# A change to a kernel

A Trainium2 kernel in raw Bass. Each change is traced through the code before it is run; then its result is given, and at the end why.

## The inputs

From the reference program:

~~~python
D_MODEL = 1024
BATCH = 1
SEQ = 128
DEPTH = 2
DEC_BATCH = 1
DEC_SEQ = 256
PAST_LEN = 128
GRID_W = 64
NA_HEADS = 8
NA_HEAD_DIM = 64
NA_WIDTH = NA_HEADS * NA_HEAD_DIM
WIN_R = 8
WIN_C = 16
NA_QB = WIN_C
NA_KBW = 2 * WIN_C
CTX_QBLOCK = 128
NEG_INF = -1e30
RET_HEADS = 4
RET_DK = 64
RET_DV = 128
RET_QK_WIDTH = RET_HEADS * RET_DK
RET_V_WIDTH = RET_HEADS * RET_DV
RET_CHUNK = 64
RET_GN_EPS = 1e-5
ROPE_BASE = 10000.0
RWKV_HEADS = 8
RWKV_N = 64
RWKV_WIDTH = RWKV_HEADS * RWKV_N
RWKV_LORA_W = 64
RWKV_LORA_A = 64
RWKV_LORA_G = 128
RWKV_DECAY_SCALE = 0.606531
RWKV_GN_EPS = 64e-5
RWKV_SIZES = (RWKV_WIDTH, RWKV_WIDTH, RWKV_WIDTH, RWKV_LORA_W, RWKV_LORA_W, RWKV_LORA_A, RWKV_LORA_A, RWKV_LORA_G)
RWKV_SHIFT_WIDTH = 3 * RWKV_WIDTH + 2 * RWKV_LORA_W + 2 * RWKV_LORA_A + RWKV_LORA_G
N_BRANCH = 3
BRANCH_WIDTH = 512
P_IN = 3 * NA_WIDTH + 2 * RET_QK_WIDTH + 2 * RET_V_WIDTH + RWKV_SHIFT_WIDTH + N_BRANCH * D_MODEL
PEER_HEADS = 8
PEER_NKEYS = 128
~~~

The reference program's inputs, by name, type and shape:

~~~text
x_prompt: float32 [1, 128, 1024]
x_sample: float32 [1, 256, 1024]
cache_na_k: float32 [1, 2, 8, 128, 64]
cache_na_v: float32 [1, 2, 8, 128, 64]
state_ret: float32 [1, 2, 2, 4, 64, 128]
state_rwkv: float32 [1, 2, 2, 8, 64, 64]
c: float32 [1, 1024]
c_ctx: float32 [1024]
w_mod: float32 [2, 1024, 6144]
b_mod: float32 [2, 6144]
w_in: float32 [2, 1024, 8064]
na_rpb: float32 [2, 8, 15, 31]
ret_decay_logit: float32 [2, 2, 4]
ret_gn_w: float32 [2, 512]
ret_gn_b: float32 [2, 512]
rwkv_mu: float32 [2, 1920]
rwkv_w0: float32 [2, 2, 512]
rwkv_w_up: float32 [2, 2, 64, 512]
rwkv_a0: float32 [2, 2, 512]
rwkv_a_up: float32 [2, 2, 64, 512]
rwkv_g_up: float32 [2, 128, 512]
rwkv_k_k: float32 [2, 512]
rwkv_k_a: float32 [2, 512]
rwkv_r_k: float32 [2, 8, 64]
rwkv_gn_w: float32 [2, 512]
rwkv_gn_b: float32 [2, 512]
w_br: float32 [2, 3, 512, 1024]
w_out: float32 [2, 1024, 1024]
ln_a_g: float32 [2, 1024]
ln_a_b: float32 [2, 1024]
ln_f_g: float32 [2, 1024]
ln_f_b: float32 [2, 1024]
peer_wq: float32 [2, 1024, 1024]
peer_keys: float32 [2, 8, 2, 128, 64]
peer_u: float32 [2, 16384, 1024]
peer_v: float32 [2, 16384, 1024]
~~~

## The kernel

This version passes the check below. Parts that the changes do not touch are left out, as marked.

~~~python
from contextlib import ExitStack
import numpy as np
import concourse.bass as bass
from concourse import mybir
ALU = mybir.AluOpType
ACT = mybir.ActivationFunctionType
F32 = mybir.dt.float32
U32 = mybir.dt.uint32
BF16 = mybir.dt.bfloat16
X_AXIS = mybir.AxisListType.X
P = 128
D = 1024
# ... lines 13 to 50 left out
    parts["iota"] = np.tile(np.arange(TOPK), (P, 1))
    parts["headsum"] = (p[:, None] // 64 == p[None, :] // 64)
    d = p % 64
    half, within = d // 32, d % 32
    first = within < 16
    partner = np.where(first, p + 16, p - 16)
    swap = np.zeros((P, P))
    swap[partner, p] = np.where(first, -1.0, 1.0)
    parts["swap"] = swap
    pos = np.arange(256)
    freqs = (1.0 / (10000.0 ** (np.arange(16, dtype=np.float32) / np.float32(16)))).astype(np.float32)
    axis_pos = np.where(half[:, None] == 0, pos[None] // GRID_W, pos[None] % GRID_W).astype(np.float32)
    ang = (axis_pos * freqs[within % 16][:, None]).astype(np.float32)
    parts["cos"] = np.cos(ang)
    parts["sin"] = np.sin(ang)
    cq, ck = p % GRID_W, np.arange(GRID_W)
    start = np.clip(cq - WIN_C // 2, 0, GRID_W - WIN_C)
    rel = ck[None] - start[:, None]
    parts["window"] = np.where((rel >= 0) & (rel < WIN_C), 0.0, -1e30)
    diff = (p[None, :] - p[:, None]).astype(np.float32)
    parts["dist"] = np.abs(diff)
    parts["tri_f"] = diff >= 0
    parts["tri_b"] = diff <= 0
    parts["far_f"] = P + diff
    parts["far_b"] = P - diff
    parts["age_f"] = np.tile(pos + 1.0, (P, 1))
    parts["age_b"] = np.tile(256.0 - pos, (P, 1))
    parts["left"] = np.stack([127.0 - p, 1.0 * p], 1)
    s = (p % C)[:, None]
    t = np.arange(C)[None]
    parts["before"] = np.concatenate([s < t, s > t], 1)
    parts["upto"] = np.concatenate([s <= t, s >= t], 1)
    lv = []
    for j in range(LEVELS):
        b = 1 << j
        same = (s // (2 * b)) == (t // (2 * b))
        lv += [same & (s // b % 2 == 0) & (t // b % 2 == 1), same & (s // b % 2 == 1) & (t // b % 2 == 0)]
    parts["levels"] = np.concatenate(lv, 1)
    parts["carry"] = np.tile((np.arange(256) % C != 0), (P, 1))
    parts["eye64"] = np.tile(np.eye(C), (2, 1))
    parts["eye"] = p[:, None] % 32 == np.arange(32)[None]
    parts["reverse"] = (p[:, None] // 64 == p[None, :] // 64) & (p[:, None] % 64 == 63 - p[None, :] % 64)
    where, cols, n = {}, [], 0
    for k, v in parts.items():
        cols.append(np.asarray(v, np.float32))
        where[k] = slice(n, n + v.shape[1])
        n += v.shape[1]
    return np.ascontiguousarray(np.concatenate(cols, 1)), where
CONSTS, WHERE = shape_constants()
TILES = {"p": 1, "s": 2}
FIRST = {"p": 0, "s": 1}
def per_mix(tag):
    nt = TILES[tag]
    p, s = int(tag == "p"), int(tag == "s")
    steps = 2 * nt
    n = {"normed": 2 * nt, "norm_T": 4 * nt, "h_ready": 4 * nt, "proj": NZ, "z_act": (NZ + 1) // 2, "z_dve": NZ // 2,
         "bias_in": 16 * 33 * s, "bias_turned": 2 * s, "bias_ready": 2 * s, "na_in": 32 * s, "na_T": 2 * p + 3 * s,
         "na_tok": 2 * p + 3 * s, "na_out": 4, "stored": 112 * p, "decay_in": 144 * p, "ret_in": 64 * s, "ret_swap": s,
         "ret_T": 2, "ret_tok": 2, "ret_kleft": p, "ret_qdec": s, "ret_head": 6 * s, "ret_o": nt, "ret_S": 2 * p,
         "ret_states": 2 * p, "ret_normed": nt, "ret_oT": nt, "ret_exp": 2, "ret_affine": nt,
         "rw_tanh_root": 2, "rw_shift": 15, "rw_in": 48, "rw_state_in": 64 * s, "rw_state": steps + s, "rw_out": p,
         "rw_vtok": 1 if p else 2}
    for name in ("na_scores", "na_biased", "na_max", "na_exp", "na_prob", "na_turned", "na_PT", "na_values"):
        n[name] = HN * nt
    for name in ("ret_rope", "ret_scores", "ret_att", "ret_ln", "ret_lg", "ret_sig", "ret_done", "rw_norm", "rw_ready", "rw_gl", "rw_turn", "rw_O", "rw_OT", "rw_bonus", "rw_gate", "rw_affine",
                 "rw_done"):
        n[name] = 1
    for name in ("rw_sq", "rw_sums", "rw_sig", "rw_lora", "rw_L", "rw_exp", "rw_prep", "keys_turned", "keys_act"):
        n[name] = 2
    for name, each in (("rw_pairs", 3), ("rw_masked", 2), ("rw_tok", 2), ("rw_M", 12), ("rw_T", 12), ("rw_XY", 12),
                       ("rw_Tc", 10), ("rw_XYp", 10), ("rw_rhs", 1), ("rw_rhsc", 1), ("rw_alpha", 2), ("rw_alphac", 2),
                       ("rw_o", 1), ("rw_S", 1)):
        n[name] = each * steps
    for name in ("gate_spread", "gate_set"):
        n[name] = 4
    for name in ("gate_mm", "gate_act", "branch_mm", "branch_dve"):
        n[name] = 24
    for name in ("out_mm", "row_T", "hrow"):
        n[name] = 2 * nt
    n.update({"merged": 8, "ln_in": 32, "x_mid": nt, "keys_in": 16, "query_mm": 8, "query_act": 8, "score_mm": 16,
              "score_act": 16})
    units = len(UNITS[tag])
    rows = P * nt
    n.update({"chosen": units, "final_tops": units, "final_exp": units, "u_used": rows, "v_used": rows, "strip": rows // 4 * s,
              "row_gelu": rows // GROUP, "row_w": rows // GROUP, "no_T": 4 * nt * s, "w_T": 4 * nt * s,
              "peer_res": 2 * nt, "lnf_in": 32, "x_done": nt})
    return n
GROUP = 16
UNITS = {"p": [(0, 0, 2), (0, 2, 2), (0, 4, 4)], "s": [(0, 0, 2), (0, 2, 2), (0, 4, 4), (1, 0, 4), (1, 4, 4)]}
UNIT_AT = {k: [P * t + TOPK * h0 for t, h0, _ in v] for k, v in UNITS.items()}
UNIT_BY = {("p", 0): [0, 12, 30], ("s", 0): [0, 16, 40, 70, 100], ("p", 1): [0, 12, 30], ("s", 1): [0, 30, 62, 122, 182]}
LEAD = {"p": 9, "s": 0}
ROWBUF = {("p", 0): 6, ("s", 0): 8, ("p", 1): 6, ("s", 1): 16}
COUNT = {"p": per_mix("p"), "s": per_mix("s")}
MIXES = [("p", 0), ("s", 0), ("p", 1), ("s", 1)]
ROWS_STAY = {m: m == ("s", 1) for m in MIXES}
N_MOD = 12 * DEPTH
MOD_STEPS = N_MOD + 2
RIDE = {"m": {"norm": (0, 5, 1), "proj": (5, 5, 39), "ret": (5, 11, 2), "prep": (11, 14, 3), "scan": (14, 26, 12),
              "gate": (26, 26, 24), "branch": (26, 26, 12), "out": (26, 26, 8), "query": (26, 26, 16)},
        "s": {"norm": (-9, -9, 1), "proj": (-9, 50, 39), "ret": (50, 56, 2), "prep": (56, 59, 3), "scan": (59, 84, 24),
              "gate": (84, 114, 24), "branch": (114, 124, 12), "out": (124, 130, 8), "query": (130, 158, 16)},
        "p": {"norm": (0, 8, 1), "proj": (8, 130, 39), "ret": (130, 146, 2), "prep": (146, 160, 3), "scan": (160, 206, 12),
              "gate": (206, 251, 24), "branch": (251, 273, 12), "out": (273, 288, 8), "query": (288, 318, 16)}}
def build(nc, a, out):
    y_prompt, y_sample, new_na_k, new_na_v, new_state_ret, new_state_rwkv = out
    ctx = ExitStack()
    with ctx:
        def sb(name, shape, dt=F32):
            return ctx.enter_context(nc.sbuf_tensor(name, shape, dt))
        sems = {}
        def sem(name):
            if name not in sems:
                sems[name] = ctx.enter_context(nc.semaphore(name))
            return sems[name]
        const = sb("const", [P, WHERE["reverse"].start])
        X = sb("X", [P, NT, D])
        hT = sb("hT", [P, KT, T])
        gate = sb("gate", [P, 2, NSEQ, D])
        lnp = sb("lnp", [P, 2, D])
        ring = sb("ring", [P, 2, RING])
        arena = sb("arena", [P, 28416])
        modT = sb("modT", [P, DEPTH, 48, NSEQ])
        pars = sb("par", [P, DEPTH, NPAR])
        stat = sb("stat", [P, 40])
        row_stat = sb("row_stat", [P, 16])
        decl = sb("decl", [P, 48])
        small = sb("small", [P, 72])
        row_small = sb("row_small", [P, 8])
        pair = [ctx.enter_context(nc.psum_tensor(f"pair{i}", [P, D], F32)) for i in range(3)]
        ps = [v[:, 512 * c:512 * (c + 1)] for v in pair for c in range(2)]
        row_sum = ctx.enter_context(nc.psum_tensor("row_sum", [P, D], F32))
        ps += [row_sum[:, 0:512], row_sum[:, 512:D]]
        def K(name):
            return const[:, WHERE[name]]
        def area(at, n, **kw):
            v = arena[:, at:at + n]
            return v.rearrange(kw.pop("r"), **kw) if kw else v
        def before(tag, l, name):
            return l * (COUNT["p"][name] + COUNT["s"][name]) + (COUNT["p"][name] if tag == "s" else 0)
        ident = K("ident")
        block = ctx.enter_context(nc.Block())
        chain = {"dve": 0, "act": 0}
        def linker(eng, key):
            def link(ins):
                chain[key] += 1
                ins.then_inc(sem(key + "_chain"), 1)
                eng.wait_ge(sem(key + "_chain"), chain[key])
            return link
        turns = {"square_ready": 0, "root_ready": 0, "row_square": 0, "row_root": 0}
        def rsqrt(dve, link, ins, v, eps, op, asked="square_ready", given="root_ready"):
            link(ins)
            turns[asked] += 1
            nc.vector.tensor_scalar(v, v, eps, None, op).then_inc(sem(asked), 1)
            dve.wait_ge(sem(given), turns[asked])
            link(nc.vector.reciprocal(v, v))
        def act_root(act, v, asked="square_ready", given="root_ready"):
            turns[given] += 1
            act.wait_ge(sem(asked), turns[given])
            nc.scalar.activation(v, v, ACT.Sqrt).then_inc(sem(given), 1)
        def dve_layer_norm(dve, link, dst, src, st=None, **kw):
            st = stat if st is None else st
            for i in range(2):
                nc.vector.bn_stats(st[:, 6 * i:6 * i + 6], src[:, 512 * i:512 * (i + 1)]).then_inc(sem("dve_chain"), 1)
                chain["dve"] += 1
            dve.wait_ge(sem("dve_chain"), chain["dve"])
            rsqrt(dve, link, nc.vector.bn_aggr(st[:, 12:14], st[:, 0:12]), st[:, 13:14], EPS, ALU.add, **kw)
            return nc.vector.tensor_scalar(dst, src, st[:, 12:13], st[:, 13:14], ALU.subtract, ALU.mult)
# ... lines 219 to 1300 left out
                    nc.vector.tensor_tensor(part(u_G, d), scores(2 + d, 0), both("before", d), ALU.mult)
# ... lines 1302 to 1590 left out
        def experts(tag, l):
# ... lines 1592 to 1597 left out
            units, unit_at, unit_by = UNITS[tag], UNIT_AT[tag], UNIT_BY[tag, l]
            NUNIT = len(units)
# ... lines 1600 to 1607 left out
            STRIP = base + 5 * P * nt
            strip = [area(STRIP + P * b, P, r="p (g x) -> p g x", g=4) for b in range(2)]
# ... lines 1610 to 1645 left out
            def final(u):
                return fs_all[u % 2][:, 0:units[u][2], :]
# ... lines 1648 to 1673 left out
                ij = ij_all[:, :, 0:nh * TOPK]
                link(nc.vector.tensor_tensor(
                    e4, e4, tif_all[:, s, 0:nh, :].rearrange("p h (o a) -> p h o a", o=1).to_broadcast([P, nh, TOPK, TOPK]),
                    ALU.mult))
                yield
                n = TOPK // 2
                while n > 1:
                    link(nc.vector.tensor_tensor(e3[:, :, 0:n], e3[:, :, 0:n], e3[:, :, n:2 * n], ALU.add))
                    yield
                    n //= 2
                link(nc.vector.tensor_tensor(ij[:, s, :].rearrange("p (x o) -> p x o", o=1), e3[:, :, 0:1], e3[:, :, 1:2],
                                             ALU.add))
                yield
            def select_unit(dve, link, u):
                t, h0, nh = units[u]
                nx = nh * TOPK
                hs = slice(h0, h0 + nh)
                f = final(u)
                cand, tif, fp_ = cand_all[:, 0:nh, :], tif_all[:, :, 0:nh, :], fp_all[:, 0:nh, :]
                fi_, ff_, tail, ij = fi_all[:, :, 0:nx], ff_all[:, :, 0:nx], tail_all[:, 0:nx], ij_all[:, :, 0:nx]
                fmax = row_max[:, 0:nh]
                dve.wait_ge(sem("score_act"), at("score_act", 2 * (h0 + nh)))
                groups = [(s, h0 + h) for h in range(nh) for s in range(2)]
                yield from top16(link, [sc[:, h, s, t, :] for s, h in groups], [top_v[:, t, s, h, :] for s, h in groups],
                                 [top_i[:, t, s, h, :] for s, h in groups])
                nc.vector.tensor_copy(tif, top_i[:, t, :, hs, :])
                nc.vector.tensor_tensor(
                    cand[:, :, 0:FULL * TOPK].rearrange("p h (a b) -> p h a b", a=FULL),
                    top_v[:, t, 0, hs, 0:FULL].rearrange("p h (a o) -> p h a o", o=1).to_broadcast([P, nh, FULL, TOPK]),
                    top_v[:, t, 1, hs, :].rearrange("p h (o b) -> p h o b", o=1).to_broadcast([P, nh, FULL, TOPK]), ALU.add)
                yield
                link(nc.vector.tensor_tensor(cand[:, :, FULL * TOPK:NCAND], top_v[:, t, 0, hs, FULL:TOPK],
                                             top_v[:, t, 1, hs, 0:1].to_broadcast([P, nh, TOPK - FULL]), ALU.add))
                yield
                yield from top16(link, [cand[:, h, :] for h in range(nh)], [f[:, h, :] for h in range(nh)],
                                 [fp_[:, h, :] for h in range(nh)])
                link(nc.vector.tensor_copy(fmax.rearrange("p (h o) -> p h o", o=1), f[:, :, 0:1]))
                nc.vector.tensor_tensor(f, f, fmax.rearrange("p (h o) -> p h o", o=1).to_broadcast([P, nh, TOPK]),
                                        ALU.subtract).then_inc(sem("final_tops"), 1)
                yield
                fpf = fp_.rearrange("p h k -> p (h k)")
                nc.vector.tensor_scalar(fi_[:, 0, :], fpf, 4, None, ALU.logical_shift_right)
                link(nc.vector.tensor_scalar(fi_[:, 1, :], fpf, 15, None, ALU.bitwise_and))
                yield
                link(nc.vector.tensor_copy(ff_, fi_))
                yield
                link(nc.vector.scalar_tensor_tensor(tail, ff_[:, 0, :], float(FULL), ff_[:, 1, :], ALU.is_ge, ALU.mult))
                yield
                nc.vector.tensor_tensor(ff_[:, 0, :], ff_[:, 0, :], tail, ALU.add)
                link(nc.vector.tensor_tensor(ff_[:, 1, :], ff_[:, 1, :], tail, ALU.subtract))
                yield
                for s in range(2):
                    link(nc.vector.tensor_tensor(
                        eqs_all[s][:, 0:nx * TOPK].rearrange("p (x a) -> p x a", a=TOPK),
                        ff_[:, s, :].rearrange("p (x o) -> p x o", o=1).to_broadcast([P, nx, TOPK]),
                        K("iota").rearrange("p (o a) -> p o a", o=1).to_broadcast([P, nx, TOPK]),
                        ALU.is_equal))
                    yield
                for s in range(2):
                    yield from pick(link, s, nh)
                link(nc.vector.scalar_tensor_tensor(ij[:, 0, :], ij[:, 0, :], float(NKEYS), ij[:, 1, :], ALU.mult, ALU.add))
                yield
                nc.vector.tensor_scalar(row_no[t][:, TOPK * h0:TOPK * (h0 + nh)], ij[:, 0, :], float(l * NKEYS * NKEYS),
                                        None, ALU.add).then_inc(sem("chosen"), 1)
                dve.wait_ge(sem("chosen"), at("chosen", u + 1))
                yield
            def dve_softmax(dve, link, u):
                t, h0, nh = units[u]
                f = final(u)
                fsum = row_small[:, 0:nh]
                dve.wait_ge(sem("final_exp"), at("final_exp", u + 1))
                link(nc.vector.tensor_reduce(fsum, f, X_AXIS, ALU.add))
                link(nc.vector.reciprocal(fsum, fsum))
                link(nc.vector.tensor_tensor(row_g[t][:, TOPK * h0:TOPK * (h0 + nh)].rearrange("p (h k) -> p h k", h=nh), f,
                                             fsum.rearrange("p (h o) -> p h o", o=1).to_broadcast([P, nh, TOPK]), ALU.mult))
            def start_at(t, q):
                return P * t + 32 * q + 40 + 12 * t
            def strip_at(t, n):
                q, i = divmod(n, 8)
                return start_at(t, q) + 4 * i
# ... lines 1754 to 1760 stand in the diff
            FETCH = sorted([(P * t + k, 0, t, k) for t in range(nt) for k in range(P)] +
                           [(sum_at(t, m), 1, t, m) for t in range(nt) for m in range(P)])
            FETCH_NO = {f[1:]: i for i, f in enumerate(FETCH)}
            def fetched_into(b):
                return sum(len(range(b, 2 * P * TILES[m[0]], ROWBUF[m])) for m in MIXES[:nth_of(tag, l)] if b < ROWBUF[m])
            def row_here(eng, which, t, k):
                i = FETCH_NO[which, t, k]
                eng.wait_ge(sem(f"row_in{i % NB}"), 16 * (fetched_into(i % NB) + i // NB + 1))
                return rowbuf[i % NB]
            def free_at(i):
                return FETCH[i][0] + (1 if FETCH[i][1] and not ON_DVE else 0)
            def row_used(eng, i):
                _, which, t, k = FETCH[i]
                if which:
                    eng.wait_ge(sem("v_used"), at("v_used", P * t + k + 1))
                else:
                    eng.wait_ge(sem("u_used"), at("u_used", P * t + k + 1))
            def pool_rows(pool):
                for _ in range(LEAD[tag]):
                    yield
                i = 0
                for v in range(END):
                    while i < len(FETCH) and (i < NB or free_at(i - NB) <= v):
                        _, which, t, k = FETCH[i]
                        if which and not ON_DVE:
                            if k % 32 == 0:
                                pool.wait_ge(sem("no_T"), at("no_T", 4 * t + k // 32 + 1))
                            offset = row_noT[t][:, token(k):token(k) + 1]
                        else:
                            if which == 0 and P * t + k in unit_at:
                                pool.wait_ge(sem("chosen"), at("chosen", unit_at.index(P * t + k) + 1))
                            offset = row_no[t][:, k:k + 1]
                        if i >= NB:
                            row_used(pool, i - NB)
                        elif i >= OWN:
                            tile_rows_ready(pool, nt - 1)
                        pool.indirect_dma_start(rowbuf[i % NB], None, v_rows if which else u_rows,
                                                bass.IndirectOffsetOnAxis(ap=offset, axis=0))\
                            .then_inc(sem(f"row_in{i % NB}"), 16)
                        i += 1
                    if v == NROW + 2:
                        pool.wait_ge(sem("u_used"), at("u_used", NROW))
                        for dst, src in ((ln_g, "ln_f_g"), (ln_b, "ln_f_b")):
                            pool.dma_start(dst, a[src][l:l + 1, :].rearrange("o (k d) -> o k d", k=KT)
                                           .to_broadcast([P, KT, P])).then_inc(sem("lnf_in"), 16)
                    yield
            def dve_rows(dve, link):
                def weigh(c):
                    t, k = divmod(GROUP * c, P)
                    cols = slice(k, k + GROUP)
                    dve.wait_ge(sem("row_gelu"), at("row_gelu", c + 1))
                    nc.vector.tensor_tensor(row_dot[t][:, cols], row_dot[t][:, cols], row_g[t][:, cols], ALU.mult)\
                        .then_inc(sem("row_w"), 1)
                def residual(t):
                    dve.wait_ge(sem("v_used"), at("v_used", P * (t + 1)))
                    for c in range(2):
                        n = 2 * t + c
                        cols = slice(512 * c, 512 * (c + 1))
                        x = X[:, t0 + t, cols]
                        nc.vector.tensor_tensor(res_tmp[c], row_acc[c][:, :], gate[:, 1, seq, cols], ALU.mult)\
                            .then_inc(sem("peer_res"), 1)
                        dve.wait_ge(sem("peer_res"), at("peer_res", n + 1))
                        link(nc.vector.scalar_tensor_tensor(x, x, ALPHA, res_tmp[c], ALU.mult, ALU.add))
                ahead = select_unit(dve, link, 0)
                for _ in range(LEAD[tag]):
                    for _ in range(10):
                        next(ahead, None)
                    yield
                for _ in ahead:
                    pass
                u, ahead, pulls = 0, iter(()), 0
                for v in range(END):
                    if u + 1 < NUNIT and v == unit_by[u]:
                        span = unit_by[u + 1] - unit_by[u]
                        ahead = select_unit(dve, link, u + 1)
                        pulls = -(-(50 + 15 * units[u + 1][2]) // span)
                    for _ in range(pulls):
                        next(ahead, None)
                    if u + 1 < NUNIT and v == unit_by[u + 1] - 1:
                        for _ in ahead:
# ... lines 1841 to 1845 left out
                    if v < NROW:
# ... lines 1847 to 1850 left out
                        nc.vector.tensor_tensor_reduce(row, row, tile_rows(t), 1.0, 0.0, ALU.mult, ALU.add,
                                                       row_dot[t][:, k:k + 1]).then_inc(sem("u_used"), 1)
                    if v >= GROUP + 4 and v % GROUP == 4 and v // GROUP - 1 < NROW // GROUP:
                        weigh(v // GROUP - 1)
                    if ON_DVE and sum_at(0, 0) <= v <= sum_at(0, P - 1):
                        k = v - sum_at(0, 0)
                        if k % GROUP == 0:
                            dve.wait_ge(sem("row_w"), at("row_w", k // GROUP + 1))
# ... lines 1859 to 1861 left out
                        else:
                            dve.wait_ge(sem("v_used"), at("v_used", k))
                            ins = nc.vector.scalar_tensor_tensor(row_sum[:, :], row, w, row_sum[:, :], ALU.mult, ALU.add)
                        ins.then_inc(sem("v_used"), 1)
                    for t in range(nt):
                        for n in range(0 if ON_DVE else 32):
                            if v == strip_at(t, n):
                                if 32 * t + n >= 2:
                                    dve.wait_ge(sem("v_used"), at("v_used", P * t + 4 * n - 4))
                                q, i = divmod(n, 8)
                                if i == 0:
                                    dve.wait_ge(sem("w_T"), at("w_T", 4 * t + q + 1))
                                w = row_wT[t][:, 32 * q:32 * q + 32].rearrange("p (c i) -> p c i", c=4)[:, :, i:i + 1]
                                nc.vector.tensor_tensor(strip[n % 2], w.to_broadcast([P, 4, 32]),
                                                        K("eye").rearrange("p (o j) -> p o j", o=1).to_broadcast([P, 4, 32]),
                                                        ALU.mult).then_inc(sem("strip"), 1)
# ... lines 1878 to 1889 left out
            def act_rows(act):
# ... lines 1891 to 1900 left out
                for v in range(END):
                    for x in range(NUNIT):
                        if v == unit_by[x] + 2:
                            act.wait_ge(sem("final_tops"), at("final_tops", x + 1))
                            nc.scalar.activation(final(x), final(x), ACT.Exp).then_inc(sem("final_exp"), 1)
                            if not ON_DVE:
                                act.wait_ge(sem("chosen"), at("chosen", x + 1))
                            t, h0, nh = units[x]
                            for q in range(0 if ON_DVE else h0 // 2, 0 if ON_DVE else (h0 + nh) // 2):
                                quarter_turned(row_noT[t], row_no[t], q).then_inc(sem("no_T"), 1)
                    if v >= GROUP + 2 and v % GROUP == 2 and v // GROUP - 1 < NROW // GROUP:
                        c = v // GROUP - 1
                        t, k = divmod(GROUP * c, P)
                        cols = slice(k, k + GROUP)
                        act.wait_ge(sem("u_used"), at("u_used", GROUP * (c + 1)))
                        nc.scalar.activation(row_dot[t][:, cols], row_dot[t][:, cols], ACT.Gelu).then_inc(sem("row_gelu"), 1)
                    for t in range(nt):
                        for q in range(0 if ON_DVE else 4):
                            if v == start_at(t, q) - 4:
                                act.wait_ge(sem("row_w"), at("row_w", 8 * t + 2 * q + 2))
                                quarter_turned(row_wT[t], row_dot[t], q).then_inc(sem("w_T"), 1)
# ... lines 1922 to 1925 left out
            def sum_half(c, m, row):
                n, g = divmod(m, 4)
                return nc.tensor.matmul(row_acc[c][32 * g:32 * g + 32, :], strip[n % 2][:, g, :],
                                        row[:, 512 * c:512 * (c + 1)], start=(n == 0), stop=(n == 31),
                                        tile_position=(0, 32 * g))
            def pe_rows(pe):
                for _ in range(LEAD[tag]):
                    yield
                for v in range(END):
                    for t in range(nt):
                        for m in range(0 if ON_DVE else P + 1):
                            if v == (sum_at(t, m) if m < P else sum_at(t, P - 1) + 1):
                                if m == 0:
                                    pe.wait_ge(sem("peer_res"), at("peer_res", 2 * t))
                                if m < P:
                                    if m % 4 == 0:
                                        pe.wait_ge(sem("strip"), at("strip", 32 * t + m // 4 + 1))
                                    sum_half(0, m, row_here(pe, 1, t, m))
                                if m:
                                    sum_half(1, m - 1, rowbuf[FETCH_NO[1, t, m - 1] % NB]).then_inc(sem("v_used"), 1)
# ... lines 1946 to 1949 left out
        def program(key, eng, mods, link=None):
# ... lines 1951 to 1960 left out
            for tag, l in MIXES:
# ... lines 1962 to 1966 left out
                riding.update(rows=make(eng, link) if key == "dve" else make(eng), at=-LEAD[tag], end=rows["end"],
# ... lines 1968 to 2026 left out
~~~

## The check

Each version is built for the chip and then run in the instruction-level simulator with its race detector on. The run must end, and the outputs must be finite and agree with the reference within bounds. A version can fail by a data race, a semaphore race, a deadlock, NaN or inf, wrong values, a read of memory that it has not written, or a refusal by the build. The simulator fills memory that was never written with NaN and refuses most reads of bytes that still belong to an earlier tile.

## Change 1, to the kernel above

~~~diff
--- before.py
+++ after.py
@@ -1754,7 +1754,7 @@
             def token(m):
                 q, n = divmod(m, 32)
                 return 32 * q + 8 * (n % 4) + n // 4
-            ON_DVE = tag == "p"
+            ON_DVE = False
             def sum_at(t, m):
                 return m + GROUP + 8 if ON_DVE else strip_at(t, m // 4) + m % 4 + 1
             END = sum_at(nt - 1, P - 1) + 4
~~~

### Trace

1. One hunk, one line: `ON_DVE = tag == "p"` becomes `ON_DVE = False`. The p mixes ("p",0) and ("p",1) now take the s path: `sum_at`, `END`, `FETCH`, `free_at`, the pool offsets (`row_noT`), the strips, the ACT turns and `pe_rows`. Semaphores touched are `no_T`, `w_T`, `strip` and `v_used` (now incremented by PE). Memory touched is `strip[0..1]`, `row_noT`, `row_wT` and `row_acc`. `per_mix` is not altered.

2. Schedule of ("p",0), nt = 1. `start_at(0, q)` = 32q + 40, so `strip_at(0, n)` = 40 + 4n and `sum_at(0, m)` = 41 + m. Trips: m = 0 at v = 41, m = 64 at 105, m = 127 at 168. END is 172, where it was 24 + 127 + 4 = 155. For the weights, `weigh` of group 2q+1 stands at v = 32q + 36, and ACT's turn at `start_at - 4` = 32q + 36 waits for `row_w` 2q + 2. The strip at v = 32q + 40 then waits for `w_T` q + 1. The producers come in time.

3. Could the six row buffers of p hang? From v = 41 two rows are fetched per step, so a fetch depends on one about three steps back. The u row at v needs v row m = v - 44 released. `sum_half(1, m)` is issued at PE's step m + 1 = v - 43, whose strip number is (v - 43)//4, written at or before DVE step v - 3. Strip n waits for `v_used` 4n - 4, whose last half is issued at PE step 37 + 4n, ahead of DVE step 40 + 4n. No cycle shows.

4. Do the turned offsets of p cover the fetches? Units (0,0,2), (0,2,2), (0,4,4) turn quarters 0, then 1, then 2 and 3, at v = 2, 14 and 32. The v rows m = 0, 32, 64 and 96 belong to v = 41, 73, 105 and 137. That is four `no_T` increments, with waits for 1 to 4, and it closes in p,0. The bodies defining `row_noT`, `row_acc` and the arena bases are left out, so their space for p cannot be checked here.

5. Counts. `"strip": rows // 4 * s, ... "no_T": 4 * nt * s, "w_T": 4 * nt * s` give 0 for p, since s = 0 there. Actual increments in ("p",0) are now strip 32 (n = 0..31), no_T 4, w_T 4. `v_used` is `rows` = 128 in both modes and still agrees. The line defining `at` is left out. Its uses, with `before` summing COUNT over earlier mixes, show an offset plus a local number.

6. Carry this into ("s",0). `before("s", 0, "strip")` = COUNT["p"]["strip"] = 0, so PE waits for strip >= 32t + m//4 + 1 = 1 at m = 0. The semaphore already stands at 32 from p,0. The first tile's largest wait, 32, is also already met. Likewise DVE waits for w_T >= 1 to 4 with 4 already there, and the pool for no_T >= 1 to 4 with 4 there.

7. Does anything else order PE's read of `strip[0]` after DVE's write at v = 40? `row_here` waits only for the gather. With NB = 8, v row 0 is FETCH entry 42 (41 u rows at times 0..40, then u row 41). Its gather waits for entry 34, u row 34, which DVE finishes at v = 34, six steps before the strip. The `peer_res` wait is for local 0. So `sum_half(0, 0, ...)` may read `strip[0]` while DVE has yet to write it, and no printed wait joins them. The Trainium skill says the engines run in parallel and synchronise only through semaphores, so the access is unordered.

8. The other two. For `no_T`, pool's `u_used` wait follows DVE's wait for `row_gelu` at v = 20, which follows ACT's turn at v = 2; that indirect path may cover the quarter. For `w_T`, ACT writes `row_wT` at its v = 36 and DVE reads it at v = 40; the printed row code between has no DVE wait on ACT after the turn, so this is a second unordered pair. Riding work there is left out.

9. Later mixes. ("p",1) starts from COUNT p + COUNT s = 64 for strip, while 32 + 64 = 96 increments precede it, so waits stay 32 too early. Overshoot only loosens `wait_ge`, so it does not hang. Each of these semaphores is incremented by one engine: strip by DVE, no_T and w_T by ACT. A given threshold is therefore met by a fixed increment, merely an old one, which points to a data race rather than a semaphore race.

10. Forecast: p,0 works by itself, but its uncounted increments satisfy the strip waits of s,0 in advance. PE's read of `strip` against DVE's write is the main fault, with `row_wT` beside it. Stale weights would also give wrong values, but the race detector meets the unordered pair first.

Verdict before the run: it fails with a data race (chance of passing: 4 in 100).

### Result

The version failed with a data race.

~~~text
RaceCondition: Single-core race (core 0)
READ(arena) without proper synchronization with prior op WRITE(arena) which is Activation instruction #721, but this READ is only synchronized with Activation instructions through #719.
Prior Instruction I-21295 : ACT Activation wait:S[row_w]>=10 out=[dt.float32@arena_set+14464:[[28416, 32], [1, 8]]] in=[dt.float32@arena_set+14720:[[28416, 32], [4, 8]], 0, 1, 0] func=ActivationFunctionType.Copy 
Current Instruction I-25900 : DVE TensorTensor wait:S[w_T]>=1 out=[dt.float32@arena_set+15488:[[28416, 128], [1, 128]]] in=[dt.float32@arena_set+14464:[[28416, 128], [8, 4], [0, 32]], dt.float32@const_set+3476:[[3508, 128], [0, 4], [1, 32]]] op=AluOpType.mult  update:S[strip]++1
~~~

## Trying a fix

Steps 5, 6 and 8 found this fault. DVE's `S[w_T]>=1` in ("s",0) is already met by the four p increments, so Activation #721, `S[row_w]>=10` (8 plus local 2), is not awaited. A repair must count p's `w_T`, `strip` and `no_T` in `per_mix`.

~~~diff
--- before.py
+++ after.py
@@ -132,6 +132,6 @@
     units = len(UNITS[tag])
     rows = P * nt
-    n.update({"chosen": units, "final_tops": units, "final_exp": units, "u_used": rows, "v_used": rows, "strip": rows // 4 * s,
-              "row_gelu": rows // GROUP, "row_w": rows // GROUP, "no_T": 4 * nt * s, "w_T": 4 * nt * s,
+    n.update({"chosen": units, "final_tops": units, "final_exp": units, "u_used": rows, "v_used": rows, "strip": rows // 4,
+              "row_gelu": rows // GROUP, "row_w": rows // GROUP, "no_T": 4 * nt, "w_T": 4 * nt,
               "peer_res": 2 * nt, "lnf_in": 32, "x_done": nt})
     return n
~~~

The counts become 32 `strip`, 4 `no_T` and 4 `w_T` for p, and stay 64, 8 and 8 for s. ("s",0) then waits for `w_T` 5 and `strip` 33, which only its own increments reach; later mixes shift likewise. Each total matches the printed increments, so no wait should hang. The remaining risk is in left-out code: the arena space of p's strips and turned tiles, and the work riding in ("p",1). The message fell in ("s",0), which favours ("p",0) being clean. Chance of passing: 85 in 100.

The patched version passed the check.

The run confirms that the counts of 32, 4 and 4 for p agree with its increments: the race is gone, no wait hangs and no other fault shows, though the patched version was not run on a chip. The patch cures the fault and gives up no part of the change. The space of p's strips and turned tiles, a doubt over left-out code, raised no error. No run tested the `strip` or `no_T` count alone.

## Why change 1 failed

The deciding rule is the code's: a cumulative wait must count every earlier mix's increments, and `before` takes them from `per_mix`. In the original kernel p ran with `ON_DVE` true and incremented none of `strip`, `no_T` and `w_T`, so zero was the right count.

The Trainium architecture page says the engines run in parallel and synchronise only through semaphores, so a chip could read old or partly written weights and sum rows wrongly (not run).

The trace in hindsight. The forecast was right. Steps 5 and 6 decided it: the zero counts for p, and waits in ("s",0) that are already met. Step 8 named the reported pair, `row_wT`.

Step 3 is false in "the u row at v needs v row m = v - 44 released". With six buffers u row v is entry 2v - 41 while both kinds are fetched, and six back is u row v - 3; it is the v row m = v - 41 that needs v row v - 44.

Step 10 called the `strip` pair "the main fault"; the message reports `row_wT`. The `strip` pair has no message of its own, and the corrected counts order it too.

Step 5 inferred the unseen `at`; the printed thresholds 10 and 1 agree. The space doubt of step 4 is settled for the checker by the patched version, which passed.

To carry over. When a change switches a mode so that a stage starts to increment cumulative semaphores, check that the table of counts per stage changes with it, and compute the first wait of the next stage that shares them.
